# A change to a kernel

A Trainium2 kernel in raw Bass. Each change is traced through the code before it is run; then its result is given, and at the end why.

## The inputs

From the reference program:

~~~python
D_MODEL = 1024
BATCH = 1
SEQ = 1024
DEPTH = 1
MEM_LEN = 256
HEAD_DIM = 64
SWA_HEADS = 8
SWA_KV_HEADS = 2
WINDOW = 128
BLOCK = 128
N_BUCKETS = 32
MAX_DISTANCE = 128
GLA_HEADS = 4
GLA_DK = 32
GLA_DV = 64
GLA_RANK = 16
GLA_TAU = 16.0
GLA_CHUNK = 32
MEM_HEADS = 4
D_FF = 2816
EPS = 1e-6
SWA_Q_W = SWA_HEADS * HEAD_DIM
SWA_KV_W = SWA_KV_HEADS * HEAD_DIM
GLA_QK_W = GLA_HEADS * GLA_DK
GLA_V_W = GLA_HEADS * GLA_DV
MEM_Q_W = MEM_HEADS * HEAD_DIM
MIX_W = SWA_Q_W + GLA_V_W + MEM_Q_W
IN_SIZES = (SWA_Q_W, SWA_KV_W, SWA_KV_W, GLA_QK_W, GLA_QK_W, GLA_V_W, GLA_V_W, GLA_RANK, MEM_Q_W)
IN_W = SWA_Q_W + 2 * SWA_KV_W + 2 * GLA_QK_W + 2 * GLA_V_W + GLA_RANK + MEM_Q_W
kernel_name = "hymba_swa_sink_gla_memxattn_macaron"
_drawn_inputs = setup_inputs
def setup_inputs(seed: int = 0) -> dict:
    key = jax.random.key(seed)
    ks = jax.random.split(key, 24)
    L, D = DEPTH, D_MODEL
    return {
        "x": _normal(ks[0], (BATCH, SEQ, D), 1.0),
        "mem": _normal(ks[1], (BATCH, MEM_LEN, D), 1.0),
        "ffn1_norm": _gain(ks[2], (L, D)),
        "ffn1_w_gate": _normal(ks[3], (L, D, D_FF), D ** -0.5),
        "ffn1_w_up": _normal(ks[4], (L, D, D_FF), D ** -0.5),
        "ffn1_w_down": _normal(ks[5], (L, D_FF, D), D_FF ** -0.5),
        "mix_norm": _gain(ks[6], (L, D)),
        "mem_norm": _gain(ks[7], (L, D)),
        "w_in": _normal(ks[8], (L, D, IN_W), D ** -0.5),
        "w_mem_kv": _normal(ks[9], (L, D, 2 * MEM_Q_W), D ** -0.5),
        "swa_q_norm": _gain(ks[10], (L, HEAD_DIM)),
        "swa_k_norm": _gain(ks[11], (L, HEAD_DIM)),
        "swa_sinks": _normal(ks[12], (L, SWA_HEADS), 0.5),
        "rel_bias": _normal(ks[13], (N_BUCKETS, SWA_HEADS), 0.2),
        "gla_w_gate_up": _normal(ks[14], (L, GLA_RANK, GLA_QK_W), GLA_RANK ** -0.5),
        "gla_b_gate": _normal(ks[15], (L, GLA_QK_W), 0.01),
        "gla_out_norm": _gain(ks[16], (L, GLA_DV)),
        "mem_q_norm": _gain(ks[17], (L, HEAD_DIM)),
        "mem_k_norm": _gain(ks[18], (L, HEAD_DIM)),
        "w_out": _normal(ks[19], (L, MIX_W, D), MIX_W ** -0.5),
        "ffn2_norm": _gain(ks[20], (L, D)),
        "ffn2_w_gate": _normal(ks[21], (L, D, D_FF), D ** -0.5),
        "ffn2_w_up": _normal(ks[22], (L, D, D_FF), D ** -0.5),
        "ffn2_w_down": _normal(ks[23], (L, D_FF, D), D_FF ** -0.5),
    }
def setup_inputs(seed=0):
    import zlib
    import numpy as np
    out = dict(_drawn_inputs(seed))
    spreads = {}
    factors = {'mem_norm': 8.0,
     'swa_q_norm': 8.0,
     'swa_k_norm': 8.0,
     'swa_sinks': 64.0,
     'rel_bias': 13.095,
     'gla_b_gate': 43.909,
     'gla_out_norm': 11.306,
     'mem_q_norm': 8.0,
     'mem_k_norm': 8.0,
     'ffn2_norm': 3.103}
    for name, (base, spread) in spreads.items():
        noise = np.random.default_rng([zlib.crc32(name.encode()), seed]).standard_normal(out[name].shape)
        drawn = base * np.exp(spread * noise) if base else spread * noise
        out[name] = __import__('jax').numpy.asarray(drawn.astype(out[name].dtype))
    for name, factor in factors.items():
        out[name] = (out[name] * factor).astype(out[name].dtype)
    return out
~~~

## The kernel

This version passes the check below. Parts that the changes do not touch are left out, as marked.

~~~python
from contextlib import ExitStack
import itertools
import numpy as np
import concourse.bass as bass
from concourse import mybir
F32 = mybir.dt.float32
F32R = mybir.dt.float32r
U8 = mybir.dt.uint8
ALU = mybir.AluOpType
ACT = mybir.ActivationFunctionType
AX = mybir.AxisListType
P = 128
D = 1024
T = 1024
KT = D // P
HALF = 512
NHALF = T // HALF
F = 2816
PAIRS = F // (2 * P)
KK = KT // 2
KB = 1024
# ... lines 22 to 24 left out
HEAD = 64
SWA_HEADS = 8
# ... lines 27 to 30 left out
GLA_DK, GLA_DV, GLA_RANK, GLA_TAU = 32, 64, 16, 16.0
# ... lines 32 to 45 left out
def split_product(nc, out, w_hi, w_lo, x_hi, x_lo, first, last, resumed=False):
# ... lines 47 to 49 left out
def build(nc, x_in, mem_in, w_gate1, w_up1, w_down1, w_proj, w_mem, w_out, w_gate2, w_up2, w_down2, gains_in,
# ... lines 51 to 53 left out
    with ctx:
        sb = lambda name, shape, dt=F32: ctx.enter_context(nc.sbuf_tensor(name, shape, dt))
        sem = lambda name: ctx.enter_context(nc.semaphore(name))
        def phase(*tensors):
            with ExitStack() as stack:
                return [stack.enter_context(nc.sbuf_tensor(name, shape, dt)) for name, shape, dt in tensors]
        ident = sb("ident", [P, P])
        ones = sb("ones", [P, P])
        head_ones_raw = phase(("head_ones_raw", [P, P], F32))[0]
        head_ones = sb("head_ones", [P, P], F32R)
        eps = sb("eps", [P, 1])
# ... lines 65 to 75 left out
        def place(at, *tensors):
            skip = [(f"skip{next(places)}", [P, at // 4], F32)] if at else []
            return phase(*skip, *tensors)[len(skip):]
        xT, hT_hi, hT_lo = place(0, ("xT", [P, KT, T], F32), ("hT_hi", [P, KT, T], F32R), ("hT_lo", [P, KT, T], F32R))
# ... lines 80 to 84 left out
        glu, rstd = place(196 * KB, ("glu", [P, NHALF, HALF], F32), ("rstd", [P, T], F32))
# ... lines 86 to 88 left out
        x_dram = nc.dram_tensor("x_dram", (D, T), F32, kind="Internal").ap()
# ... lines 90 to 113 left out
        squares = {0: place(128 * KB, ("squares0", [P, KT, HALF], F32))[0],
# ... lines 115 to 125 left out
        p_hi, p_lo = place(120 * KB, ("p_hi", [P, 3, D], F32R), ("p_lo", [P, 3, D], F32R))
        p_raw = place(184 * KB, ("p_raw", [P, 3, D], F32))[0]
        (PT1, spans, Pg1, A_T0, A_T1, decays, edges, k_hat_tok, state, span_end, chunk_decay, row_max, shift, sink_shift,
         sink_exp, row_sum, row_inv) = place(
            120 * KB,
# ... lines 131 to 137 left out
        square_hi = place(180 * KB, ("square_hi", [P, 2, HALF], F32R))[0]
        square_lo = place(196 * KB, ("square_lo", [P, 2, HALF], F32R))[0]
        bias, Pg0 = place(184 * KB, ("bias", [P, SWA_HEADS, 2 * P], F32), ("Pg0", [P, 4, 2 * P], F32))
        P_of = [Pg0[:], Pg1[:], rstd[:].rearrange("p (h k) -> p h k", h=4)]
        PT = (glu, PT1, glu)
        ps = ctx.enter_context(nc.psum_tensor("ps", [P, 8, HALF], F32))
        BANK_X, BANK_Y, BANK_BIAS, BANK_WARM, BANK_NORM = (0, 2), (1, 3), 4, 5, 6
# ... lines 145 to 149 left out
        gains_scaled, masks_ready = sem("gains_scaled"), sem("masks_ready")
        mem_landed, bias_stored, bias_landed = sem("mem_landed"), sem("bias_stored"), sem("bias_landed")
        gains_landed, rel_bias_landed = sem("gains_landed"), sem("rel_bias_landed")
        bias_row_summed, bias_row_ready = sem("bias_row_summed"), sem("bias_row_ready")
        p_landed = [sem(f"p_landed{i}") for i in range(3)]
        p_hi_ready = sem("p_hi_ready")
        p_ready = sem("p_ready")
        (tok_summed, proj_ready, proj_taken, mem_hi_ready, mem_lo_ready, mem_split, mem_summed, mem_rooted, mem_normed, gate_ready,
         gate_biased, gate_min, gate_log, gate_summed, pool_product, diag_summed, diag_taken, head_squared, head_summed,
         head_rooted, head_normed, out_gate_tanh, out_gate_ready, out_added, gla_gated, gla_hi_ready, gla_lo_ready, state_cleared,
         head_inverted) = [sem(n) for n in (
            "tok_summed proj_ready proj_taken mem_hi_ready mem_lo_ready mem_split mem_summed mem_rooted mem_normed gate_ready "
# ... lines 162 to 164 left out
        scored, probs_ready, inverted, scaled, turned, pt_ready, values_done, shifted, sums_ready = [sem(n) for n in (
            "scored probs_ready inverted scaled turned pt_ready values_done shifted sums_ready").split()]
        (biased, swa_hi_ready, swa_lo_ready, mem_y_hi_ready, mem_y_lo_ready, spans_landed, span_summed, decay_ready, q_gated,
         k_gated, edge_ready, diag_set, level_ready, level_taken, k_hat_turned, k_hat_copied, kv_ready, state_ready,
         state_spread, o_ready, o_copied) = [sem(n) for n in (
# ... lines 170 to 172 left out
        const_landed = sem("const_landed")
        const_set = sem("const_set")
        x_landed = [sem(f"x_landed{i}") for i in range(8)]
# ... lines 176 to 182 stand in the diff
        squared = sem("squared")
        sumsq_added = sem("sumsq_added")
        norm_summed = sem("norm_summed")
        norm_rooted = sem("norm_rooted")
# ... lines 187 to 192 stand in the diff
        w_summed, op_hi, op_ready = sem("w_summed"), sem("op_hi"), sem("op_ready")
        wd_summed = {n: sem(f"wd_summed{n}") for n in ("S1", "S2", "S3", "S4")}
        prod_done, copied, added, silued, acted, act_t = [sem(n) for n in "prod_done copied added silued acted act_t".split()]
        act_stored = {r: sem(f"act_stored{r}") for r in PARTS}
        wd_landed = {q: [sem(f"wd_landed{q}_{c}") for c in range(3)] for q in ("11", "12", "21", "22")}
# ... lines 198 to 205 stand in the diff
        def lower(t, l):
            s = P >> (l + 1)
            return t.rearrange("p (a u c) -> p a u c", u=2, c=s)[:, :, 0, :]
# ... lines 209 to 214 left out
        class Base:
            def __init__(self, f):
                self.pair = f * PAIRS
                self.part = f * len(HEAD_PARTS) * KK
# ... lines 219 to 245 left out
        def part_count(f, r, j):
            return Base(f).part + HEAD_PARTS.index(r) * KK + j + 1
        def scaled_x(f, m, h):
            r = (("T1", "T4"), ("T3", "B22"))[h][m // KK]
            return part_raw(f, r, m % KK)
# ... lines 251 to 257 left out
        def prep_scale(dve, f, m):
            x_in_place(dve, f, 0, m)
            nc.vector.tensor_scalar(scaled_x(f, m, 0), part(xT, m, 0), gains[:, 2 * f, m:m + 1], None, ALU.mult
                                    ).then_inc(x_scaled, 1)
# ... lines 262 to 270 stand in the diff
            else:
                x_in_place(dve, f, h, m)
                ins = nc.vector.scalar_tensor_tensor(out=at, in0=part(xT, m, h), scalar=gains[:, 2 * f, m:m + 1], in1=by,
# ... lines 274 to 295 left out
        def part_source(f, r, j):
            return part_raw(f, {"B11": "T1", "B21": "T4", "B12": "T3", "T1": "T2", "T2": "B22"}.get(r, r), j)
        def split_hi(act, f, r, j):
            if r[0] == "B":
                act.wait_ge(x_normed, x_normed_count(f, int(r[2]) - 1, j + KK * (int(r[1]) - 1)))
            else:
                act.wait_ge(part_added[r], f * KK + j + 1)
            if r in (("T3", "T4"), ("T2", "T3"))[f]:
                act.wait_ge(prod_done, Base(f).head_prod + HEAD_PARTS.index("B12") * 4 + 4)
            nc.scalar.activation(part_hi_of(f, r, j), part_source(f, r, j), ACT.Copy).then_inc(part_hi, 1)
        def split_lo(dve, f, r, j):
            dve.wait_ge(part_hi, part_count(f, r, j))
            if r == "T2":
                dve.wait_ge(part_ready, part_count(f, "T1", j))
# ... lines 310 to 316 stand in the diff
            return ring8[:] if u == RING else ring[:, (u + RING - 1) % RING, :, :]
        def head_op_hi(act, f, u):
            q, x = UNITS[u]
            act.wait_ge(w_landed[x][q], 16 * (Base(f).pair + 1))
            if u == RING and f == 1:
                act.wait_ge(norm_summed, 3 * NHALF)
            nc.scalar.activation(unit_slot(u)[:, 0, :], w_of(x, q), ACT.Copy).then_inc(op_hi, 1)
# ... lines 324 to 330 left out
        def head_tensor(pe, f):
            b = Base(f)
            for part_i, r in enumerate(HEAD_PARTS[:4]):
                h = int(r[2]) - 1
                units = list(range(4 * (int(r[1]) - 1), 4 * int(r[1])))
                if f == 0 and r == "B11":
                    pe.wait_ge(op_ready, b.head_op + 2)
                    for k in range(KK):
                        pe.wait_ge(part_ready, part_count(f, r, k))
                        kc = slice(k * P, (k + 1) * P)
                        for u in units[:2]:
                            mm = split_product(nc, ps[:, pair_bank(h, 0, u), :], unit_slot(u)[:, 0, kc],
                                               unit_slot(u)[:, 1, kc], part_hi_of(f, r, k), part_lo_of(f, r, k),
# ... lines 344 to 349 stand in the diff
                    pe.wait_ge(op_ready, b.head_op + u + 1)
                    first = u % 4 == 0
                    if f == 1 and u == 2:
                        pe.wait_ge(out_added, 2 * KT)
                    for k in range(KK):
                        if first:
                            pe.wait_ge(part_ready, part_count(f, r, k))
                        kc = slice(k * P, (k + 1) * P)
                        mm = split_product(nc, ps[:, pair_bank(h, int(q[0]) - 1, x), :], unit_slot(u)[:, 0, kc],
# ... lines 359 to 364 stand in the diff
            b = Base(f)
            act.wait_ge(prod_done, b.head_prod + 8 * h + 5 + 2 * a)
# ... lines 367 to 373 stand in the diff
            dve.wait_ge(silued, 4 * b.pair + 2 * h + a + 1)
            dve.wait_ge(prod_done, b.head_prod + 8 * h + 6 + 2 * a)
            wait(dve, act_t, 4 * b.pair)
            for name in ("B11", "B21", "B22"):
                wait(dve, act_stored[name], 16 * b.pair)
            nc.vector.tensor_tensor(out_[:], ps[:, pair_bank(h, a, 1), :], at[:], ALU.mult).then_inc(acted, 1)
        def w_source(f, x, q, i, later):
            rows = slice(0, PAIRS * P) if q[0] == "1" else slice(PAIRS * P, F)
            half = slice(0, HALF) if q[1] == "1" else slice(HALF, D)
            return ffn_weights[f][x][rows, half][bass.ds(i * P + later * P, P), :]
        def w_of(x, q):
            return w_raw[:, x, ("11", "12", "21", "22").index(q), :]
        def load_w(sp, f, x, q, i, later=0):
# ... lines 387 to 401 left out
        def split_op_hi(act, f, i, e):
# ... lines 403 to 410 left out
            nc.scalar.activation(ring[:, e % RING, 0, :], op_source(e), ACT.Copy).then_inc(op_hi, 1)
# ... lines 412 to 416 left out
        def ahead(i, s, last):
# ... lines 418 to 420 left out
            return None if last else (i + 1, e - OPS)
# ... lines 422 to 491 left out
        def head_scalar(act, f):
            def hi(r):
                for j in range(KK):
                    split_hi(act, f, r, j)
            def ops(*es):
                for e in es:
                    split_op_hi(act, f, 1, e)
# ... lines 499 to 507 left out
        def ffn_scalar(act, f):
            b = Base(f)
            def copy_x(i, x, done, dst, free):
# ... lines 511 to 515 left out
                nc.scalar.activation(dst[:], ps[:, BANK_X[x], :], ACT.Copy).then_inc(copied, 1)
# ... lines 517 to 562 left out
        def head_vector(dve, f):
# ... lines 564 to 569 left out
            def ops(*es):
                for e in es:
                    split_op_lo(dve, f, 1, e)
# ... lines 573 to 664 left out
        def store_act(sp, f, r, i):
# ... lines 666 to 669 left out
            else:
                order = ("B11", "B21", "B12", "B22") if isinstance(i, int) and i == 0 else ("B11", "B22", "B21")
                wait(sp, acted, 4 * n + order.index(r) + 1)
# ... lines 673 to 724 left out
        def down_op_hi(act, f, k):
# ... lines 726 to 733 left out
            nc.scalar.activation(down_ring[:, down_slot(k), 0, :], down_source(f, k), ACT.Copy).then_inc(op_hi, 1)
# ... lines 735 to 866 left out
        def down_sync(sp, f):
# ... lines 868 to 877 left out
            for r in ("B22", "B21"):
# ... lines 879 to 886 left out
            for r in ("B11", "B22", "B21", "T1", "T2", "T3", "T4"):
# ... lines 888 to 900 left out
        def spans_pool(pool):
# ... lines 902 to 908 left out
            for l in range(SPLITS):
                c = P >> (l + 1)
                mid = lower(at, l)[:, :, c - 1:c].to_broadcast([P, HEAD // c, c])
# ... lines 912 to 915 left out
        def norm_steps(n):
            if n == 2:
                return [(m, h) for h in range(NHALF) for m in range(KT)]
# ... lines 919 to 922 left out
        def split_count(n, m, h):
            return norm_steps(n).index((m, h)) + 1
        def norm_sum(pe, n, halves=range(NHALF)):
            for h in halves:
# ... lines 927 to 932 stand in the diff
            c = square_count(2, KT - 1, h)
            pe.wait_ge(squared, c)
            nc.tensor.matmul(ps[:, BANK_NORM + h, :], ones[:, :], glu[:, c % 2, :], start=False, stop=True
                             ).then_inc(norm_summed, 1)
        def norm_root(act, n, halves=range(NHALF)):
            for h in halves:
                bank = ps[:, BANK_NORM + h, :]
                act.wait_ge(norm_summed, NHALF * n + h + 1)
                nc.scalar.activation(bank, bank, ACT.Sqrt, bias=eps[:, 0:1], scale=1.0 / D).then_inc(norm_rooted, 1)
        def norm_recip(dve, n, halves=range(NHALF)):
            for h in halves:
                dve.wait_ge(norm_rooted, NHALF * n + h + 1)
                nc.vector.reciprocal(rstd[:, h * HALF:(h + 1) * HALF],
                                     ps[:, BANK_NORM + h, :]).then_inc(rstd_ready, 1)
                dve.wait_ge(rstd_ready, NHALF * n + h + 1)
        def part(tensor, m, h):
            return tensor[:, m, h * HALF:(h + 1) * HALF]
        def norm_hi(act, n, m, h):
# ... lines 951 to 953 left out
            nc.scalar.activation(part(hT_hi, m, h), part(xT, m, h), ACT.Copy,
                                 scale=gains[:, n, m:m + 1]).then_inc(h_hi_ready, 1)
        def square_steps(n):
            if n == 1:
                return norm_steps(1)
            return [(m, h) for m in range(5) for h in range(NHALF)] + [(m, h) for h in range(NHALF) for m in range(5, KT)]
        def add_count(n, m, h):
            added_on_pool = [(i, j) for i, j in square_steps(n) if n == 1 or i < KT - 1]
            return 2 * KT * (n - 1) + added_on_pool.index((m, h)) + 1
        def square_count(n, m, h):
            return 2 * KT * (n - 1) + square_steps(n).index((m, h)) + 1
        def sumsq_count(n):
            return 2 * KT * n
        def norm_square(act, n, m, h):
# ... lines 968 to 970 left out
            earlier = square_steps(n).index((m, h)) - 2
            if earlier < 0:
                wait(act, sumsq_added, c - 2)
            elif n == 2 and square_steps(n)[earlier] == (KT - 1, 0):
                act.wait_ge(norm_summed, 2 * NHALF + 1)
# ... lines 976 to 979 left out
            nc.scalar.activation(glu[:, c % 2, :], part(xT, m, h), ACT.Square).then_inc(squared, 1)
# ... lines 981 to 1016 left out
        def unit_scalar(act, u):
# ... lines 1018 to 1029 left out
            nc.scalar.activation(p_hi[:, s, :], p_raw[:, s, :], ACT.Copy).then_inc(p_hi_ready, 1)
# ... lines 1031 to 1059 left out
        for i, (n, _) in enumerate(groups):
# ... lines 1061 to 1064 left out
        normed = [("mk0", 0), ("mk1", 0)] + [(n, h) for n in ("k", "q0", "q1", "q2", "q3", "mq0", "mq1")
                                             for h in range(NHALF)]
        def normed_at(i):
            n, h = normed[i]
            cols = slice(h * HALF, (h + 1) * HALF)
            if n[:2] == "mk":
                return mkT[:, int(n[2]), :], head_gains[:, 3:4]
            if n[:2] == "mq":
                return mqT[:, int(n[2]), cols], head_gains[:, 2:3]
            if n[0] == "q":
                return qT[:, int(n[1]), cols], head_gains[:, 0:1]
            return kT[:, cols], head_gains[:, 1:2]
        def width(i):
            return MEM if normed[i][0][:2] == "mk" else HALF
        GLA_OUT = len(normed)
# ... lines 1080 to 1083 left out
        def head_square(act, i, src, w):
            wait(act, head_summed, i - 1)
            if i < GLA_OUT:
                nc.scalar.activation(square_hi[:, i % 2, 0:w], src, ACT.Square).then_inc(head_squared, 1)
            nc.scalar.activation(head_buffer(i, w), src, ACT.Square).then_inc(head_squared, 1)
# ... lines 1089 to 1106 left out
        def head_root(act, i, w):
            act.wait_ge(head_summed, i + 1)
            nc.scalar.activation(head_bank(i, w), head_bank(i, w), ACT.Sqrt, bias=eps[:, 0:1],
                                 scale=1.0 / HEAD).then_inc(head_rooted, 1)
        def head_norm(dve, i, at, gain, w):
            dve.wait_ge(head_rooted, i + 1)
            bank = head_bank(i, w)
            nc.vector.reciprocal(bank, bank).then_inc(head_inverted, 1)
# ... lines 1115 to 1129 left out
        def proj_tensor(pe):
            for i, (n, h) in enumerate(groups):
# ... lines 1132 to 1136 left out
                wait(pe, proj_taken, i - 3)
                if i == NG - 2:
                    pe.wait_ge(diag_taken, 1)
                if i == NG - 1:
                    spans_of(pe, 0)
                    pe.wait_ge(proj_taken, NG - 2)
                    pe.wait_ge(head_normed, len(normed))
# ... lines 1144 to 1188 left out
                if small and small[0] == "gate":
                    g = small[1]
                    pe.wait_ge(proj_taken, gi[("glr", g)] + 1)
# ... lines 1192 to 1195 left out
                    mm.then_inc(gate_ready, 1)
                elif small:
# ... lines 1198 to 1200 left out
                    head_sum(pe, j, width(j))
# ... lines 1202 to 1208 left out
        def mem_split_scalar(act):
            act.wait_ge(mem_landed, 16)
            for k in range(KT):
                nc.scalar.activation(memT_hi[:, k, :], memT[:, k, :], ACT.Copy,
                                     scale=mem_gain[:, k:k + 1]).then_inc(mem_hi_ready, 1)
# ... lines 1214 to 1219 left out
        def proj_scalar(act):
            mem_split_scalar(act)
            act.wait_ge(tok_summed, 1)
            nc.scalar.activation(ps[:, 5, 0:KT], ps[:, 5, 0:KT], ACT.Sqrt, bias=eps[:, 0:1],
                                 scale=1.0 / D).then_inc(mem_rooted, 1)
            norm_root(act, 1)
            act.wait_ge(mem_lo_ready, KT)
            nc.scalar.activation(memT[:], memT[:], ACT.Square).then_inc(mem_split, 3)
            nc.scalar.activation(head_ones[:], head_ones_raw[:], ACT.Copy).then_inc(head_squared, 1)
            for i, (n, h) in enumerate(groups):
                for u in prefetch.get(i, []):
                    unit_scalar(act, u)
                if i == NB - 1:
                    act.wait_ge(mem_summed, 1)
                    nc.scalar.activation(ps[:, 5, KT:KT + 2], ps[:, 5, KT:KT + 2], ACT.Sqrt, bias=eps[:, 0:1],
# ... lines 1235 to 1246 stand in the diff
                    bank = ps[:, 4 + g, :]
                    act.wait_ge(gate_min, g + 1)
                    nc.scalar.activation(bank, bank, ACT.Abs).then_inc(gate_log, 1)
                    act.wait_ge(gate_log, 3 * g + 1)
                    nc.scalar.activation(bank, bank, ACT.Exp, scale=-1.0).then_inc(gate_log, 1)
                    act.wait_ge(gate_log, 3 * g + 2)
# ... lines 1253 to 1258 stand in the diff
            nc.vector.reciprocal(rstd_tok[:, 0:KT], ps[:, 5, 0:KT]).then_inc(mem_normed, 1)
            dve.wait_ge(mem_normed, 1)
            for i, (n, h) in enumerate(groups):
                if i == 3:
                    norm_recip(dve, 1)
                if i == NB:
                    dve.wait_ge(mem_rooted, 3)
                    nc.vector.reciprocal(rstd_tok[:, KT:KT + 2], ps[:, 5, KT:KT + 2]).then_inc(mem_normed, 1)
                    nc.vector.reciprocal(memT[:, 0, :], ps[:, 4, 0:MEM]).then_inc(mem_normed, 1)
# ... lines 1268 to 1281 left out
                elif n == "mv":
                    ins = nc.vector.tensor_scalar(mv[:, h, :], bank[:, 0:2 * P], rstd_tok[:, KT + h:KT + h + 1], None,
                                                  ALU.mult)
                elif n in ("mk0", "mk1"):
                    ins = nc.vector.tensor_tensor(mkT[:, int(n[2]), :], bank[:, 0:MEM], memT[:, 0, :], ALU.mult)
                elif n == "gq":
                    ins = nc.vector.scalar_tensor_tensor(out=gqk[:, 0, cols], in0=bank, scalar=float(GLA_DK) ** -0.5,
                                                         in1=rstd[:, cols], op0=ALU.mult, op1=ALU.mult)
                elif n == "glr":
                    ins = nc.vector.tensor_tensor(glu[0:GLA_RANK, h, :], bank[0:GLA_RANK, :],
                                                  rstd[0:GLA_RANK, cols], ALU.mult)
                else:
# ... lines 1294 to 1297 left out
                    ins = nc.vector.tensor_tensor(dst, bank, rstd[:, cols], ALU.mult)
                ins.then_inc(proj_taken, 1)
                small = delayed(i)
                if small and small[0] == "gate":
# ... lines 1302 to 1304 left out
                    dve.wait_ge(gate_ready, g + 1)
                    nc.vector.tensor_tensor(of, of, gate_bias[:].unsqueeze(1).to_broadcast([P, 4, P]), ALU.add
# ... lines 1307 to 1387 left out
        def denominators(dve, u, n):
# ... lines 1389 to 1393 left out
            nc.vector.reciprocal(row_inv[:, hs], row_sum[:, hs]).then_inc(inverted, 1)
        def mix_tensor(pe):
# ... lines 1396 to 1430 left out
            def turn_k_hat(n):
                pe.wait_ge(edge_ready, n + 1)
                pe.wait_ge(level_taken, SPLITS * (n + 1))
                nc.tensor.transpose(ps[:, VALUE_BANK, 0:P], edges[:, n % 2, 1, :], ident[:, :]).then_inc(k_hat_turned, 1)
# ... lines 1435 to 1475 left out
            for n in range(NB):
                more = n + 1 < NB
                mem_scores(n)
                if n == 0:
                    pe.wait_ge(proj_taken, NG)
# ... lines 1481 to 1505 left out
        def mix_scalar(act):
            def gate_decays(n):
# ... lines 1508 to 1514 left out
                nc.scalar.activation(decays[:, 0:SPLITS + 1, :],
                                     ps[:, SPAN_BANK:SPAN_BANK + 2, :].rearrange("p b (l t) -> p (b l) t", t=P), ACT.Exp,
                                     scale=1.0 / GLA_TAU).then_inc(decay_ready, 1)
                act.wait_ge(decay_ready, 4 * n + 1)
                nc.scalar.activation(chunk_decay[:, n:n + 1], total, ACT.Exp).then_inc(decay_ready, 1)
                nc.scalar.activation(decays[:, SPLITS + 1, :], ps[:, SPAN_BANK + 1, 3 * P:4 * P], ACT.Exp, bias=total,
                                     scale=-1.0 / GLA_TAU).then_inc(decay_ready, 1)
# ... lines 1522 to 1550 left out
            def k_hat_copy(n):
                act.wait_ge(k_hat_turned, n + 1)
                wait(act, kv_ready, n)
                nc.scalar.activation(k_hat_tok[:], ps[:, VALUE_BANK, 0:P], ACT.Copy).then_inc(k_hat_copied, 1)
# ... lines 1555 to 1558 left out
            def out_gate(n):
                wait(act, out_gate_ready, n)
                nc.scalar.activation(tanh_of[:], ggT[:, :, blk(n)], ACT.Tanh, scale=0.5).then_inc(out_gate_tanh, 1)
# ... lines 1562 to 1569 left out
            def mem_hi(n):
                act.wait_ge(values_done, unit_count(2, n))
                nc.scalar.activation(hT_hi[:, 6:8, blk(n)], ps[:, O_BANK, 2 * P:4 * P].rearrange("p (j t) -> p j t", j=2),
                                     ACT.Copy).then_inc(mem_y_hi_ready, 1)
# ... lines 1574 to 1598 left out
        def mix_vector(dve):
# ... lines 1600 to 1604 left out
            def mem_denominators(n):
                dve.wait_ge(probs_ready, probs_count(2, n))
                wait(dve, scaled, scaled_count(2, n - 1))
                nc.vector.reciprocal(row_inv[:, 8:12], row_sum[:, 8:12]).then_inc(inverted, 1)
# ... lines 1609 to 1677 left out
        def mix_pool(pool):
# ... lines 1679 to 1689 left out
            def scale(u, n):
# ... lines 1691 to 1702 left out
            pool.wait_ge(head_summed, len(normed))
# ... lines 1704 to 1723 left out
        def gla_hi(act, c):
            j, cols, at = gla_item(c)
            act.wait_ge(gla_gated, c + 1)
            nc.scalar.activation(hT_hi[:, 4 + j, cols], at, ACT.Copy).then_inc(gla_hi_ready, 1)
# ... lines 1728 to 1777 left out
        def out_scalar(act):
            square = lambda c: head_square(act, GLA_OUT + c, gla_item(c)[2], HALF)
# ... lines 1780 to 1791 left out
            for i, (m, h) in enumerate(square_steps(2)):
# ... lines 1793 to 1795 left out
                if i == OUT_NORM - 1:
# ... lines 1797 to 1799 left out
                    norm_root(act, 2, [0])
                if i == OUT_NORM:
                    for j in range(KK):
                        split_hi(act, 1, "B11", j)
# ... lines 1804 to 1806 left out
        def out_vector(dve):
# ... lines 1808 to 1817 left out
            for i, g in enumerate(OUT_ORDER):
                m, h = g // 2, g % 2
                if i == OUT_NORM:
                    for u in range(2):
                        head_op_lo(dve, 1, u)
                    norm_recip(dve, 2, [0])
                if i == OUT_NORM + 1:
                    for j in range(KK):
                        prep_norm(dve, 1, 0, j)
                        if j:
                            split_lo(dve, 1, "B11", j - 1)
                    split_lo(dve, 1, "B11", KK - 1)
# ... lines 1830 to 1833 left out
                nc.vector.tensor_tensor(part(xT, m, h), ps[:, out_bank(g), :], part(xT, m, h), ALU.add
# ... lines 1835 to 1838 left out
        def x_sync(sp, h):
            for c in range(4):
                sp.dma_start(xT[:, 2 * c:2 * c + 2, h * HALF:(h + 1) * HALF],
                             x_in.rearrange("(m p) t -> p m t", p=P)[:, 2 * c:2 * c + 2, h * HALF:(h + 1) * HALF]
                             ).then_inc(x_landed[4 * h + c], 16)
        def spill_x(sp, i):
# ... lines 1845 to 1862 stand in the diff
                    load_w(sp, 0, x, q, 0)
            for dst, src in consts:
                sp.dma_start(dst, src).then_inc(const_landed, 16)
# ... lines 1866 to 1873 left out
            sp.dma_start(bias[:], skewed.rearrange("h (p u) -> p h u", u=ROW - 1)[:, :, 0:2 * P]).then_inc(bias_landed, 16)
            sp.wait_ge(proj_ready, last_group[PROJ.index("mq1")])
# ... lines 1876 to 1899 left out
        def _(pool):
            nc.gpsimd.memset(eps[:], EPS).then_inc(const_set, 1)
            nc.gpsimd.memset(ones[:], 1.0).then_inc(const_set, 1)
            nc.gpsimd.memset(rel_bias[:], MASKED).then_inc(const_set, 1)
            pool.wait_ge(bias_row_ready, 1)
            pool.dma_start(bias_dram.rearrange("(h p u) -> h p u", h=SWA_HEADS, p=P),
                           bias_row[:].unsqueeze(1).to_broadcast([SWA_HEADS, P, ROW])).then_inc(bias_stored, 16)
# ... lines 1907 to 1909 left out
            pool.wait_ge(proj_taken, gi[("gq", 1)] + 1)
            nc.gpsimd.tensor_tensor(ggT[:, 0, :], gqk[:, 0, :], gqk[:, 1, :], ALU.mult).then_inc(pool_product, 1)
            for i in range(GLA_OUT):
                head_square_lo(pool, i, width(i))
# ... lines 1914 to 1918 left out
        def _(act):
            act.dma_start(gains[:], gains_in).then_inc(gains_landed, 16)
            act.wait_ge(const_set, 3)
            act.dma_start(rel_bias[0:N_BUCKETS, :], rel_bias_in).then_inc(rel_bias_landed, 16)
            act.dma_start(bucket_of[:], bucket_of_in).then_inc(rel_bias_landed, 16)
            nc.scalar.activation(rstd_tok[:, 0:1], eps[:], ACT.Sqrt)
            def square(m, h):
                act.wait_ge(x_landed[4 * h + m // 2], 16)
                nc.scalar.activation(squares[h][:, m, :], part(xT, m, h), ACT.Square).then_inc(x_squared, 1)
            def hi(f, r):
                for j in range(KK):
                    split_hi(act, f, r, j)
            def ops(f, *us):
                for u in us:
# ... lines 1933 to 1948 stand in the diff
                norm_hi(act, 1, m, h)
                norm_square(act, 1, m, h)
# ... lines 1951 to 1953 left out
            ops(1, 4, 5)
            hi(1, "B21")
            ops(1, 6, 7)
            norm_root(act, 2, [1])
            ffn_scalar(act, 1)
        @block.vector
        def _(dve):
            dve.wait_ge(gains_landed, 16)
            def prep(f):
                def ops(*us):
                    for u in us:
                        head_op_lo(dve, f, u)
# ... lines 1966 to 1974 stand in the diff
                            split_lo(dve, f, "B11", j - 1)
                    split_lo(dve, f, "B11", KK - 1)
                    ops(2, 3)
                    dve.wait_ge(bias_row_summed, 1)
                    nc.vector.tensor_copy(bias_row[:], ps[0:SWA_HEADS, BANK_BIAS, 0:ROW]).then_inc(bias_row_ready, 1)
                for j in range(KK):
# ... lines 1981 to 1990 stand in the diff
            for c, by in ((0, float(HEAD) ** -0.5), (2, float(HEAD) ** -0.5), (4, 0.5)):
                nc.vector.tensor_scalar(head_gains[:, c:c + 1], head_gains[:, c:c + 1], by, None,
                                        ALU.mult).then_inc(gains_scaled, 1)
            nc.vector.tensor_reduce(head_of[:], ident[:].rearrange("p (h d) -> p h d", d=GLA_DK), AX.X, ALU.add
# ... lines 1995 to 2003 left out
        @block.tensor
        def _(pe):
# ... lines 2006 to 2022 stand in the diff
            mix_tensor(pe)
            out_tensor(pe)
            ffn_tensor(pe, 1)
def _columns(w):
    return np.ascontiguousarray(w.reshape(KT, P, -1, P).transpose(2, 1, 0, 3)).reshape(-1, D)
# ... lines 2028 to 2046 left out
def kernel(**inputs):
# ... lines 2048 to 2051 left out
    at = {"q": 0, "k": 512, "v": 640, "gq": 768, "gk": 896, "gv": 1024, "gg": 1280, "glr": 1536, "mq": 1552}
# ... lines 2053 to 2061 left out
    swa_rows = w_out[:SWA_HEADS * HEAD].reshape(2, 4, HEAD, D).transpose(1, 0, 2, 3).reshape(-1, D)
# ... lines 2063 to 2095 left out
~~~

## The check

Each version is built for the chip and then run in the instruction-level simulator with its race detector on. The run must end, and the outputs must be finite and agree with the reference within bounds. A version can fail by a data race, a semaphore race, a deadlock, NaN or inf, wrong values, a read of memory that it has not written, or a refusal by the build. The simulator fills memory that was never written with NaN and refuses most reads of bytes that still belong to an earlier tile.

## Change 1, to the kernel above

~~~diff
--- before.py
+++ after.py
@@ -176,7 +176,7 @@
         consts = [(mem_gain[:], mem_gain_in), (head_gains[:], head_gains_in),
                   (sinks[:], sinks_in.rearrange("(a n) -> a n", a=1).to_broadcast([P, SWA_HEADS])),
                   (gate_bias[:], gate_bias_in.rearrange("n a -> a n").to_broadcast([P, P])), (gate_up_w[:], gate_up_in),
-                  (ident[:], ident_in), (head_ones_raw[:], head_ones_in)]
+                  (head_ones_raw[:], head_ones_in)]
         NCONST = len(consts)
         h_hi_ready = sem("h_hi_ready")
         h_ready = sem("h_ready")
@@ -187,6 +187,7 @@
         rstd_ready = sem("rstd_ready")
         masks_landed, span_built, spans_stored = sem("masks_landed"), sem("span_built"), sem("spans_stored")
         x_squared, x_scaled, x_normed = [sem(n) for n in "x_squared x_scaled x_normed".split()]
+        rstd_step = sem("rstd_step")
         part_added = {n: sem(f"part_added{n}") for n in ("T1", "T2", "T3", "T4")}
         part_hi, part_ready = sem("part_hi"), sem("part_ready")
         w_landed = [{q: sem(f"w_landed{x}_{q}") for q in ("11", "12", "21", "22")} for x in range(2)]
@@ -198,8 +199,7 @@
         b_landed = [sem(f"b_landed{i}") for i in range(DOWN_RING // 2)]
         xr_landed = [sem(f"xr_landed{i}") for i in range(4)]
         step_done, tile_done, down_added = sem("step_done"), sem("tile_done"), sem("down_added")
-        x_spilled = sem("x_spilled")
-        y_stored = sem("y_stored")
+        x_stored = sem("x_stored")
         def upper(t, l):
             s = P >> (l + 1)
             return t.rearrange("p (a u c) -> p a u c", u=2, c=s)[:, :, 1, :]
@@ -262,9 +262,13 @@
         def x_normed_count(f, h, m):
             return f * 2 * KT + h * KT + m + 1
         def prep_norm(dve, f, h, m):
-            if m == 0:
+            at, by = scaled_x(f, m, h), rstd[:, h * HALF:(h + 1) * HALF]
+            if f == 0 and h == 0 and m < KK:
+                by = ps[:, BANK_NORM + h, :]
+                if m == 0:
+                    dve.wait_ge(rstd_step, rstd_spread(h))
+            elif m == (KK if f == 0 and h == 0 else 0):
                 dve.wait_ge(rstd_ready, NHALF * 2 * f + h + 1)
-            at, by = scaled_x(f, m, h), rstd[:, h * HALF:(h + 1) * HALF]
             if f == 0 and h == 0 and m < KK:
                 dve.wait_ge(x_scaled, m + 1)
                 ins = nc.vector.tensor_tensor(at, at, by, ALU.mult)
@@ -310,7 +314,7 @@
             if r == "B22":
                 dve.wait_ge(x_normed, x_normed_count(f, 1, KT - 1))
                 if f == 1:
-                    dve.wait_ge(x_spilled, 16 * 2 * KT)
+                    dve.wait_ge(x_stored, 16 * 2 * KT)
             nc.vector.tensor_tensor(part_lo_of(f, r, j), part_source(f, r, j), part_hi_of(f, r, j).bitcast(F32), ALU.subtract
                                     ).then_inc(part_ready, 1)
         def unit_slot(u):
@@ -344,6 +348,10 @@
                                                k == 0, False, True)
                             if k == KK - 1:
                                 mm.then_inc(prod_done, 1)
+                    pe.wait_ge(x_squared, 2 * KT)
+                    for m in range(3, KT):
+                        mm = tok_sum(1, m, False, m == KT - 1)
+                    mm.then_inc(norm_summed, 1)
                     units = units[2:]
                 for u in units:
                     q, x = UNITS[u]
@@ -359,6 +367,8 @@
                                            unit_slot(u)[:, 1, kc], part_hi_of(f, r, k), part_lo_of(f, r, k),
                                            r[1] == "1" and k == 0, r[1] == "2" and k == KK - 1, True)
                     mm.then_inc(prod_done, 1)
+                    if f == 0 and r == "B11" and u == 2:
+                        rstd_rows(pe, 1)
                     if f == 1 and r == "B11" and first:
                         norm_sum_out(pe, 1)
         def head_silu(act, f, h, a, at):
@@ -367,7 +377,7 @@
             act.wait_ge(x_normed, x_normed_count(f, 1, KT - 1))
             wait(act, acted, 4 * b.pair)
             if f == 1:
-                act.wait_ge(x_spilled, 16 * 2 * KT)
+                act.wait_ge(x_stored, 16 * 2 * KT)
             nc.scalar.activation(at[:], ps[:, pair_bank(h, a, 0), :], ACT.Silu).then_inc(silued, 1)
         def head_gated(dve, f, h, a, at, out_):
             b = Base(f)
@@ -927,6 +937,37 @@
                 pe.wait_ge(sumsq_added, sumsq_count(n))
                 nc.tensor.matmul(ps[:, BANK_NORM + h, :], ones[:, :], rstd[:, h * HALF:(h + 1) * HALF],
                                  start=True, stop=True).then_inc(norm_summed, 1)
+        QUARTER = P // 4
+        tok_rstd = place(196 * KB, ("tok_rstd", [P, NHALF, P], F32))[0]
+        def tok_inverted(h):
+            return 2 * h + 1
+        def rstd_spread(h):
+            return 2 * h + 2
+        def tok_bank(h):
+            return ps[:, (BANK_WARM, BANK_NORM + 1)[h], 0:P]
+        def tok_sum(h, m, first, last):
+            for t in range(4):
+                mm = nc.tensor.matmul(tok_bank(h)[t * QUARTER:(t + 1) * QUARTER, :], ones[:, 0:QUARTER],
+                                      squares[h][:, m, t * P:(t + 1) * P], start=first, stop=last)
+            return mm
+        def rstd_rows(pe, h):
+            pe.wait_ge(rstd_step, tok_inverted(h))
+            for t in range(4):
+                mm = nc.tensor.matmul(ps[:, BANK_NORM + h, t * P:(t + 1) * P],
+                                      ident[:, t * QUARTER:t * QUARTER + 1].to_broadcast([P, P]), tok_rstd[:, h, :],
+                                      start=True, stop=True)
+            mm.then_inc(rstd_step, 1)
+        def tok_root(act, h):
+            act.wait_ge(norm_summed, h + 1)
+            nc.scalar.activation(tok_bank(h), tok_bank(h), ACT.Sqrt, bias=eps[:, 0:1], scale=1.0 / D
+                                 ).then_inc(norm_rooted, 1)
+        def tok_recip(dve, h):
+            dve.wait_ge(norm_rooted, h + 1)
+            nc.vector.reciprocal(tok_rstd[:, h, :], tok_bank(h)).then_inc(rstd_step, 1)
+        def rstd_copy(act, h):
+            act.wait_ge(rstd_step, rstd_spread(h))
+            nc.scalar.activation(rstd[:, h * HALF:(h + 1) * HALF], ps[:, BANK_NORM + h, :], ACT.Copy
+                                 ).then_inc(rstd_ready, 1)
         def norm_sum_out(pe, h):
             pe.wait_ge(sumsq_added, add_count(2, KT - 2, h))
             nc.tensor.matmul(ps[:, BANK_NORM + h, :], ones[:, :], rstd[:, h * HALF:(h + 1) * HALF], start=True, stop=False)
@@ -1235,12 +1276,6 @@
                                          scale=1.0 / D).then_inc(mem_rooted, 1)
                     nc.scalar.activation(ps[:, 4, 0:MEM], ps[:, 4, 0:MEM], ACT.Sqrt, bias=eps[:, 0:1],
                                          scale=1.0 / D).then_inc(mem_rooted, 1)
-                if (n, h) in normed:
-                    j = normed.index((n, h))
-                    act.wait_ge(proj_taken, i + 1)
-                    if j == 0:
-                        act.wait_ge(gate_ready, 2)
-                    head_square(act, j, normed_at(j)[0], width(j))
                 small = delayed(i)
                 if small and small[0] == "gate":
                     g = small[1]
@@ -1253,6 +1288,12 @@
                     nc.scalar.activation(bank, bank, ACT.Ln, bias=ones[:, 0:1]).then_inc(gate_log, 1)
                 elif small:
                     head_root(act, small[1], width(small[1]))
+                if (n, h) in normed:
+                    j = normed.index((n, h))
+                    act.wait_ge(proj_taken, i + 1)
+                    if j == 0:
+                        act.wait_ge(gate_ready, 2)
+                    head_square(act, j, normed_at(j)[0], width(j))
         def proj_vector(dve):
             mem_split_vector(dve)
             dve.wait_ge(mem_rooted, 1)
@@ -1845,18 +1886,19 @@
             g = OUT_ORDER[i]
             m, h = g // 2, g % 2
             sp.wait_ge(out_added, i + 1)
-            sp.dma_start(x_dram[m * P:(m + 1) * P, h * HALF:(h + 1) * HALF], part(xT, m, h)).then_inc(x_spilled, 16)
+            sp.dma_start(x_dram[m * P:(m + 1) * P, h * HALF:(h + 1) * HALF], part(xT, m, h)).then_inc(x_stored, 16)
         def y_sync(sp):
             for m, h in norm_steps(1):
                 sp.wait_ge(down_added, x_final(1, m, h))
-                sp.dma_start(out[m * P:(m + 1) * P, h * HALF:(h + 1) * HALF], part(xT, m, h)).then_inc(y_stored, 16)
-            sp.wait_ge(y_stored, 16 * 2 * KT)
+                sp.dma_start(out[m * P:(m + 1) * P, h * HALF:(h + 1) * HALF], part(xT, m, h)).then_inc(x_stored, 16)
+            sp.wait_ge(x_stored, 16 * 4 * KT)
         block = ctx.enter_context(nc.Block())
         @block.sync
         def _(sp):
             x_sync(sp, 0)
             for x in range(2):
                 load_w(sp, 0, x, "11", 0)
+            sp.dma_start(ident[:], ident_in).then_inc(rel_bias_landed, 16)
             x_sync(sp, 1)
             for q in ("21", "12", "22"):
                 for x in range(2):
@@ -1933,16 +1975,23 @@
                     head_op_hi(act, f, u)
             for m in range(KT):
                 square(m, 0)
-            ops(0, 0, 1)
-            norm_root(act, 0, [0])
-            for m in range(KT):
+            ops(0, 0)
+            tok_root(act, 0)
+            ops(0, 1)
+            for m in range(KK):
                 square(m, 1)
+            for j in range(KK):
+                split_hi(act, 0, "B11", j)
+                square(KK + j, 1)
+            rstd_copy(act, 0)
             ops(0, 2, 3)
-            hi(0, "B11")
+            tok_root(act, 1)
             ops(0, 4, 5)
-            hi(0, "B21")
+            split_hi(act, 0, "B21", 0)
+            rstd_copy(act, 1)
+            for j in range(1, KK):
+                split_hi(act, 0, "B21", j)
             ops(0, 6, 7)
-            norm_root(act, 0, [1])
             ffn_scalar(act, 0)
             act.wait_ge(const_landed, 16 * NCONST)
             for m, h in norm_steps(1)[12:]:
@@ -1966,9 +2015,9 @@
                 if f == 0:
                     for m in range(KK):
                         prep_scale(dve, f, m)
-                    ops(0, 1)
-                    norm_recip(dve, 0, [0])
-                if f == 0:
+                    ops(0)
+                    tok_recip(dve, 0)
+                    ops(1)
                     for j in range(KK):
                         prep_norm(dve, f, 0, j)
                         if j:
@@ -1981,10 +2030,13 @@
                     prep_norm(dve, f, 0, KK + j)
                     if j:
                         split_lo(dve, f, "B21", j - 1)
+                    elif f == 0:
+                        tok_recip(dve, 1)
                 ops(4)
                 split_lo(dve, f, "B21", KK - 1)
                 ops(5, 6, 7)
-                norm_recip(dve, 2 * f, [1])
+                if f == 1:
+                    norm_recip(dve, 2, [1])
             prep(0)
             ffn_vector(dve, 0)
             dve.wait_ge(const_landed, 16 * NCONST)
@@ -2006,17 +2058,26 @@
             pe.wait_ge(const_set, 3)
             for _ in range(WARM):
                 nc.tensor.matmul(ps[:, BANK_WARM, 0:P], ones[:, :], ones[:, :], start=True, stop=True)
-            def sum_squares(h):
-                for m in range(KT):
-                    pe.wait_ge(x_squared, KT * h + m + 1)
-                    mm = nc.tensor.matmul(ps[:, BANK_NORM + h, :], ones[:, :], squares[h][:, m, :], start=m == 0,
-                                          stop=m == KT - 1)
-                mm.then_inc(norm_summed, 1)
-            sum_squares(0)
-            pe.wait_ge(rel_bias_landed, 32)
+            def keep_warm(times):
+                for _ in range(times):
+                    nc.tensor.matmul(ps[:, 0, 0:P], ones[:, :], ones[:, :], start=True, stop=True)
+            for m in range(KT):
+                pe.wait_ge(x_squared, m + 1)
+                mm = tok_sum(0, m, m == 0, m == KT - 1)
+                if m % 2 and m < KT - 1:
+                    keep_warm(1)
+            mm.then_inc(norm_summed, 1)
+            pe.wait_ge(rel_bias_landed, 48)
             nc.tensor.matmul(ps[0:SWA_HEADS, BANK_BIAS, 0:ROW], rel_bias[:, :], bucket_of[:, :], start=True, stop=True
                              ).then_inc(bias_row_summed, 1)
-            sum_squares(1)
+            pe.wait_ge(x_squared, KT + 1)
+            tok_sum(1, 0, True, False)
+            keep_warm(2)
+            rstd_rows(pe, 0)
+            for m in (1, 2):
+                pe.wait_ge(x_squared, KT + m + 1)
+                tok_sum(1, m, False, False)
+            keep_warm(2)
             ffn_tensor(pe, 0)
             pe.wait_ge(const_landed, 16 * NCONST)
             proj_tensor(pe)
~~~

### Trace

1. Diff in order.
- `consts` loses ident, so NCONST goes from 7 to 6.
- New semaphore `rstd_step`. `x_spilled` and `y_stored` merge into `x_stored`.
- `prep_norm` for f=0, h=0, m<4 reads bank 6 directly.
- `head_tensor` gains late `tok_sum(1, 3..7)` and `rstd_rows(pe, 1)` after u=2.
- New helpers use `tok_rstd` (196 KB, 1 KiB per partition) and banks 5, 6 and 7.
- `proj_scalar` runs `head_square` after the delayed small.
- Ident is loaded on the sync queue under `rel_bias_landed`, now waited at 48.
- The head orders on scalar, vector and tensor change; `keep_warm` writes bank 0.

2. Does any ident reader lose its wait? `pe.wait_ge(rel_bias_landed, 48)` equals the three printed DMAs: rel_bias, bucket_of and ident. No partial value is used. `rstd_rows(pe, 0)` comes after it on PE. Vector reads ident in `tensor_reduce` far later, and it has already waited on `bias_row_summed`, which a PE matmul after the 48 wait raises. Each remaining entry of `consts` raises `const_landed` by 16, and the waits use `16 * NCONST`. Ident is covered.

3. Can y stores satisfy the spill waits at 256? The spills give 16·16 = 256. `y_sync` starts after `down_added` reaches `x_final(1, m, h)`, the end of FFN 2, which needs the gated products. Those come after scalar's `x_stored` wait in `head_silu` and vector's in `split_lo` for B22. The final wait is 16·4·8 = 512 = 256 + 256. There is no ambiguous increment.

4. Values of `tok_sum`. For t=0..3 the output is partitions 32t..32t+31, columns 0:128, from `ones[:, 0:QUARTER]` and square columns 128t..128t+127. All 32 rows of a quadrant hold the token sum. Output starts are 0/32/64/96, legal column tiles. `start` at m=0 clears only that bank and that quadrant, as the Trainium skill's PSUM page states, so the four groups in one bank do not clear one another. For h=0, m runs 0..7. For h=1, m=0 starts, 1 and 2 continue, and `range(3, KT)` gives 3..7 with stop at 7. Every m appears once.

5. Values of `rstd_rows`. lhsT[k, i] = ident[k, 32t], so out[i, n] = tok_rstd[32t, n], placed in columns 128t.. of the bank. That is rstd for each token on every partition. The four `start=True` writes take disjoint columns; clearing bits leaves data, and nothing accumulates there afterwards. All 128 partitions of `tok_rstd` are written by the reciprocal, so zero times garbage cannot give NaN. A zero-step broadcast column is a free-dimension step, and partitions still come from dim 0. Vector's multiply has only one PSUM input.

6. `rstd_step` sequence: `tok_recip(0)` 1, `rstd_rows(0)` 2, `tok_recip(1)` 3, `rstd_rows(1)` 4. PE waits 1 and 3; the spread waits are 2 and 4. Could vector's second increment arrive before PE's first? Vector's `prep_norm` at m=0 waits for 2 before it reaches `tok_recip(1)`. The increments are a chain.

7. Bank 6: vector reads it in `prep_norm` m=0..3 and scalar reads it in `rstd_copy(act, 0)`. Reads against reads on one bank collide. Scalar first runs `split_hi(act, 0, "B11", j)` for j=0..3, and j=3 waits for `x_normed` 4, raised by the last of those vector reads. From m=4 vector uses rstd after `rstd_ready` 1. The two readers are separated.

8. Bank 7: PE sums, `norm_summed` 2, scalar root, `norm_rooted` 2, vector reciprocal, `rstd_step` 3, PE overwrites, step 4, scalar copy, `rstd_ready` 2. The h=1 parts wait for `rstd_ready` 2, so B12 products into a shared bank follow. Did a B11 product use bank 7? `pair_bank` is left out, but the old norm for h=1 lived in bank 7 throughout B11 and was read after it, so h=0 products are elsewhere. Bank 5: warm matmuls precede `tok_sum(0)` on PE. Any product follows `part_ready`, which follows `tok_recip(0)`. Bank 0 from `keep_warm` has no reader, and the first product restarts it on the same engine.

9. Deadlock in head 0. PE sums half 0 after `x_squared` 1..8. Scalar does op 0, root, op 1, squares to 12; vector does op 0, recip, op 1. PE waits 9, spreads, waits 10 and 11, then does B11 units 0 and 1. Scalar's `split_hi` of part j needs only `x_normed`; squares 13..16 follow each split. PE then waits 16, finishes the sums, and raises `norm_summed` 2. Scalar, past `rstd_copy(0)` and ops 2, 3, roots. PE's u=2 needs `op_ready` 3, done by vector before the B21 loop. Vector at j=0 does m=4 (`rstd_ready` 1) and `tok_recip(1)`; PE spreads; scalar's `split_hi(B21, 0)` needs `x_normed` 5, then it copies. Vector's j=1 `split_lo` needs that earlier part_hi. No cycle, and the orders of op_hi, part_hi and x_normed are unchanged.

10. Lifetime of `squares[1]`, now read later. The old h=1 normalization also followed `norm_summed` 2, and still does through `rstd_ready` 2. Old B11 splits and operand copies had no wait on the PE sum, so they could not have shared those bytes safely. Writers gated by high `prod_done` counts still follow the sum.

11. `tok_rstd` shares bytes with `glu[:, 0, 0:256]`. Head 0's silu waits for `prod_done` 5, after PE's last read. `ring8` may lie there, as its f=1 wait suggests. RING is left out; if its unit is 6 or 7, its write follows `rstd_copy(act, 1)`, hence PE's read. The places of bucket_of, rel_bias and bias_row are left out, and so is RING, so this overlap is only partly closed.

12. `proj_scalar`: root or gate now precedes square at trip i. A square from the same trip feeding its own root would hang. `delayed(i)` is left out; its name and the PE wait `head_normed, len(normed)` before the last group point to earlier squares. `head_square` still waits for `proj_taken` i+1, for `gate_ready` 2 at j=0, and for `head_summed` j−1, and PE's sum for an earlier j needs nothing from square i. No cycle appears in print.

13. Forecast: no certain fault is found. The riskiest new access is the bank 6 read by scalar beside vector's, closed by `split_hi(act, 0, "B11", j)` at j=3. What remains is the unseen tenants of 196 KB and `delayed`. A pass is expected.

Verdict before the run: it passes the check (chance of passing: 82 in 100).

### Result

The version passed the check. It also gave the right result on a Trainium2 chip.

## Why change 1 passed

A near version deadlocked:

~~~text
DeadlockException: Deadlock detected!
simulate(): machine quiescent with 52 timeline(s) still parked — deadlock:
  core 0 I-1210: parked on SemWait { wait: SyncWait { sync_type: semaphore, id: 108, ant_name: Some("bias_row_ready"), wait_mode: sem_ge_imm, wait_value: Some(1), wait_reg: None }, receive_overhead_ns: 8 }
  core 0 I-1922: parked on SemWait { wait: SyncWait { sync_type: semaphore, id: 195, ant_name: Some("x_normed"), wait_mode: sem_ge_imm, wait_value: Some(1), wait_reg: None }, receive_overhead_ns: 8 }
[cut]
~~~

From that version to this one:

~~~diff
--- before.py
+++ after.py
@@ -1899,4 +1899,5 @@
             for x in range(2):
                 load_w(sp, 0, x, "11", 0)
+            sp.dma_start(ident[:], ident_in).then_inc(rel_bias_landed, 16)
             x_sync(sp, 1)
             for q in ("21", "12", "22"):
~~~

The easiest place to break is the moved identity load. The change takes `(ident[:], ident_in)` out of `consts`, and the tensor queue now stops at `pe.wait_ge(rel_bias_landed, 48)`. Three transfers raise that semaphore by 16 each: `rel_bias` and `bucket_of` on the scalar queue, and `sp.dma_start(ident[:], ident_in).then_inc(rel_bias_landed, 16)` on the sync queue. Only the full sum of 48 lets the tensor queue pass, so `rstd_rows(pe, 0)` reads a landed `ident`.

The near version lacks exactly that third transfer, so its total stays at 32. The tensor queue then never reaches the bias-row matmul or `rstd_rows(pe, 0)`. Without `bias_row_summed`, `bias_row_ready` stays at 0, which fits the printed wait of I-1210. Without the second `rstd_step`, `prep_norm` cannot start and `x_normed` stays at 0, which fits I-1922. The tensor engine's own wait is likely among the cut lines. The counting rule comes from the code; the message confirms the two waits downstream.

The second risk is bank 6, read by vector in `prep_norm` and by scalar in `rstd_copy`. The PSUM skill page counts two readers of one bank and quadrant as a collision. `split_hi(act, 0, "B11", j)` at j=3 waits for `x_normed` 4, which ends vector's reads first.

The trace in hindsight. The forecast was right. Step 2 decided it: it matched 48 with three transfers of 16, the line the near version lacks. Steps 6, 7 and 9 close the handoff chain and bank 6; their values 1 to 4, 4 and 16 recount correctly. Steps 8, 10, 11 and 12 lean on left-out lines: `pair_bank`, the place of `squares`, `RING` and the tenants near 196 KB, and `delayed`. The pass shows that none of these doubts fails in the simulator. The chip's right result is separate evidence for the run made there.

To carry over. When a load moves from one counted semaphore to another, recount both totals: the number of transfers times 16 must reach every wait, and each reader of the moved data must come after the new wait.
